# A change to a kernel

A Trainium2 kernel in raw Bass. Each change is traced through the code before it is run; then its result is given, and at the end why.

## The inputs

From the reference program:

~~~python
D_MODEL = 1024
BATCH = 1
SEQ = 256
DEPTH = 1
DEC_BATCH = 1
DEC_SEQ = 64
PAST_LEN = 512
CHUNK = 64
EPS = 1e-6
D_S5 = 512
S5_GROUP = 16
S5_GROUPS = D_S5 // S5_GROUP
S5_STATE = 64
ML_HEADS = 4
ML_HEAD_DIM = 128
D_ML = ML_HEADS * ML_HEAD_DIM
N_EXPERTS = 32
TOP_K = 4
D_FF = 1024
SWIGLU_LIMIT = 7.0
SWIGLU_ALPHA = 1.702
MOE_BLOCK = 128
D_IN = D_S5 + 4 * D_ML + 2 * ML_HEADS + 2 * D_MODEL
kernel_name = 'hybrid_s5_mlstm_moe_stream_step'
~~~

The reference program's inputs, by name, type and shape:

~~~text
x_prompt: float32 [1, 256, 1024]
x_sample: float32 [1, 64, 1024]
state_s5_re: float32 [1, 1, 32, 64]
state_s5_im: float32 [1, 1, 32, 64]
state_ml_C: float32 [1, 1, 4, 128, 128]
state_ml_n: float32 [1, 1, 4, 128]
state_ml_m: float32 [1, 1, 4]
norm_mix: float32 [1, 1024]
w_in: float32 [1, 1024, 4616]
b_ig: float32 [1, 4]
b_fg: float32 [1, 4]
s5_a_re: float32 [1, 32, 64]
s5_a_im: float32 [1, 32, 64]
s5_log_dt: float32 [1, 32]
s5_b_re: float32 [1, 32, 64, 16]
s5_b_im: float32 [1, 32, 64, 16]
s5_c_re: float32 [1, 32, 16, 64]
s5_c_im: float32 [1, 32, 16, 64]
s5_d: float32 [1, 512]
w_s5_glu: float32 [1, 512, 2048]
ml_gn: float32 [1, 512]
w_ml_out: float32 [1, 512, 1024]
w_out: float32 [1, 1024, 1024]
norm_moe: float32 [1, 1024]
w_router: float32 [1, 1024, 32]
b_router: float32 [1, 32]
w_gate_up: float32 [1, 32, 1024, 2048]
b_gate_up: float32 [1, 32, 2048]
w_down: float32 [1, 32, 1024, 1024]
b_down: float32 [1, 32, 1024]
norm_final: float32 [1024]
~~~

## The kernel

This version passes the check below. Parts that the changes do not touch are left out, as marked.

~~~python
from contextlib import ExitStack
import numpy as np
import concourse.bass as bass
from concourse import mybir
P = 128
ALU = mybir.AluOpType
ACT = mybir.ActivationFunctionType
AX_X = mybir.AxisListType.X
F32 = mybir.dt.float32
BF16 = mybir.dt.bfloat16
I32 = mybir.dt.int32
U32 = mybir.dt.uint32
D = 1024
DK = D // P
TP, TS = 256, 64
T = TP + TS
TILES = [(0, 128), (128, 128), (256, 64)]
CH = 64
NC = T // CH
NCP = TP // CH
DS5, S5G, S5C, S5P = 512, 32, 16, 64
NJ = S5G * S5P // P
H, HD = 4, 128
NE, TOPK, FF = 32, 4, 1024
FK = FF // P
SLOT = 64
MAXB = -(-T // SLOT)
EPS = 1e-6
LIMIT, ALPHA = 7.0, 1.702
# ... lines 30 to 37 left out
C_ID, C_TRI, C_ONE, C_SLOT, C_EXP = 0, 128, 256, 384, 512
# ... lines 39 to 41 left out
CHUNK = 2048
GU_CHUNKS, DN_CHUNKS = DK, FK // 2
CHUNKS = GU_CHUNKS + DN_CHUNKS
def shape_constants():
    c = np.zeros((P, C_ALL), np.float32)
    r = np.arange(P)
# ... lines 48 to 54 stand in the diff
    for par in range(2):
# ... lines 56 to 60 left out
def hybrid_stream_step(nc, a, out):
    with ExitStack() as ctx:
        def sb(name, shape, dt=F32):
            return ctx.enter_context(nc.sbuf_tensor(name, shape, dt))
        sems = {}
        def S(name):
            if name not in sems:
                sems[name] = ctx.enter_context(nc.semaphore(name))
            return sems[name]
        class Order:
            def __init__(self, eng, name):
                self.eng, self.sem, self.count = eng, S(name), 0
            def start(self, ins):
                self.count += 1
                ins.then_inc(self.sem, 1)
            def wait(self):
                self.eng.wait_ge(self.sem, self.count)
# ... lines 78 to 81 left out
        m2 = sb("m2", [P, 12288])
        acc = sb("acc", [P, 3, D])
        xnT = sb("xnT", [P, DK, T])
        uT = sb("uT", [P, 4, T])
        oT = sb("oT", [P, 4, T])
# ... lines 87 to 90 left out
        st = sb("st", [P, 24])
        tab = sb("tab", [P, NE, 6])
        sm = sb("sm", [P, 640])
        rm = sb("rm", [H, T])
# ... lines 95 to 102 stand in the diff
            n = len(t.shape)
            if n == 2:
                return t[:, :]
            names = " ".join("abcde"[:n - 1])
            return t.rearrange(f"p {names} -> p ({names})")
        def cut(ap, *dims):
            names = "abcde"[:len(dims)]
            return ap.rearrange(f"p ({' '.join(names)}) -> p {' '.join(names)}", **dict(zip(names, dims)))
# ... lines 111 to 113 left out
            def take(self, *dims):
                n = int(np.prod(dims))
                self.at += n
                assert self.at <= self.end
                return cut(self.buf[:, self.at - n:self.at], *dims) if len(dims) > 1 else self.buf[:, self.at - n:self.at]
# ... lines 119 to 143 left out
        prm = w.take(20, P)[0:NJ]
        (A_RE, A_IM, H0R, H0I, DAI, RED, MAG, COS, SIN, FR, FI, X0, X1, X2, DEN, LDT) = range(16)
# ... lines 146 to 149 left out
        gS, gM = gates[:, 0], gates[:, 1]
        wr = cut(m2[:, 0:3 * CHUNK], 3, CHUNK)
        w = Space(m2, 3 * CHUNK)
        xn = w.take(3, D)
        w = Space(m2, 3 * CHUNK)
        ttmp = [w.take(NJ // 2, P), w.take(NJ // 2, P)]
# ... lines 156 to 165 stand in the diff
        hb = w.take(FK, 2, SLOT)
        osb = w.take(2 * 512)
        xeT, sg, hT = w.take(DK, SLOT), w.take(FK, SLOT), w.take(FK, SLOT)
# ... lines 169 to 171 left out
        cur = w.take(6)
# ... lines 173 to 184 stand in the diff
        pcol = w.take(7, NJ)
# ... lines 186 to 193 left out
        msk = w.take(3, NE)
        tk = w.take(NE)
# ... lines 196 to 219 left out
        for g, dmas in enumerate(groups):
            total[g % 3] += 16 * len(dmas)
# ... lines 222 to 230 stand in the diff
        for j in range(NJ + 2):
            if j < NJ:
                plan[S5_AT + j].append(("s5_in", j))
            if j >= 2:
                plan[S5_AT + j].append(("s5_out", j - 2))
        for c in range(NC):
# ... lines 237 to 248 stand in the diff
        block = ctx.enter_context(nc.Block())
        def expert_chunk(eng, c, e):
            dst = ring[:, c * CHUNK:(c + 1) * CHUNK]
            if c < GU_CHUNKS:
                src = a["w_gate_up"][0, bass.ds(e, 1), c * P:(c + 1) * P, :].rearrange("a p n -> p (a n)")
            else:
                k = 2 * (c - GU_CHUNKS)
                src = a["w_down"][0, bass.ds(e, 1), k * P:(k + 2) * P, :].rearrange("a (k p) n -> p (a k) n", p=P)
                dst = cut(dst, 2, D)
            eng.dma_start(dst, src).then_inc(S(f"w_landed{c}"), 16)
        @block.sync
        def _(sp):
            for i, (t0, n) in enumerate(TILES):
                sp.dma_start(acc[0:n, i, :], x_rows[i]).then_inc(S(f"x_landed{i}"), 16)
            sp.dma_start(cst[:, :], a["consts"][:, 0:C_KEEP]).then_inc(S("cst_landed"), 16)
            for g, dmas in enumerate(groups):
                if g >= 3:
                    sp.wait_ge(S("group_used"), g - 2)
                for kk, c0, src in dmas:
                    dst = cut(wr[:, g % 3], kk, CHUNK // kk)[:, :, c0:c0 + src.shape[2]]
                    sp.dma_start(dst, src).then_inc(S(f"slot_landed{g % 3}"), 16)
                if g == 23:
                    sp.wait_ge(S("hT_read"), NC)
                    sp.wait_ge(S("cn_ready"), NC)
# ... lines 273 to 279 stand in the diff
                        expert_chunk(sp, c, 0)
                if g == 26:
# ... lines 282 to 288 stand in the diff
            with sp.Fori(1, NE) as e:
                before = sp.value_load(cum[0:1, bass.ds(e, 1)], min_val=1, max_val=NE * MAXB)
                for c in range(CHUNKS):
                    sp.wait_ge(S("chunks_used"), before * CHUNKS + (c + 1))
                    expert_chunk(sp, c, e)
            for i, (t0, n) in enumerate(TILES):
                sp.wait_ge(S("y_ready"), i + 1)
                sp.dma_start(y_rows[i], acc[0:n, i, :]).then_inc(S("y_stored"), 16)
            sp.wait_ge(S("y_stored"), 48)
        @block.tensor
        def _(pe):
            def turn(dst, src, n):
                return pe.transpose(dst, src, ident[0:n, 0:n])
# ... lines 302 to 314 stand in the diff
                pe.sem_inc(S("group_used"), 1)
            def s5_columns(_):
# ... lines 317 to 320 left out
            def gate_rows(_):
# ... lines 322 to 325 left out
            def biases(_):
# ... lines 327 to 330 left out
            def state_in(_):
# ... lines 332 to 411 left out
            def chunk(c):
# ... lines 413 to 420 left out
                mm.then_inc(S("a_done"), 1)
                if c > 0:
                    if c < NCP:
                        pe.wait_ge(S("cn_ready"), c)
                    state = cn[:, c % 2] if c < NCP else cn0
                    for h in range(H):
                        mm = pe.matmul(two(4, h, CH), qT[:, h, c * CH:(c + 1) * CH], state[:, h, :], start=True, stop=True)
# ... lines 428 to 434 stand in the diff
            def turn_chunk(c):
                pe.wait_ge(S("hn_ready"), c + 1)
                for h in range(H):
# ... lines 438 to 444 stand in the diff
                    turn(psum[:, 6, h * P:(h + 1) * P], cn[:, s, h, 0:HD], P)
                turn(psum[0:H, 7, 0:P], cn[:, s, :, HD], P).then_inc(S("co_done"), 1)
            def s5_out_states(_):
                pe.wait_ge(S("fin_ready"), 2 * NJ)
                pe.wait_ge(S("hT_read"), NC)
# ... lines 450 to 452 left out
            steps = dict(s5_columns=s5_columns, gate_rows=gate_rows, biases=biases, state_in=state_in,
                         c_matrix=c_matrix, b_matrix=b_matrix, row_columns=row_columns, decay_matrix=decay_matrix,
                         s5_in=s5_in, s5_out=s5_out, natural=natural, scores=scores, chunk=chunk, turn=turn_chunk,
                         states_out=states_out, s5_out_states=s5_out_states)
# ... lines 457 to 466 left out
            for j in range(T_GLU):
                project(j, j // 2, DK, xnT, (j % 2) * P)
                if j % 2 == 1:
                    group_used(j)
# ... lines 471 to 485 stand in the diff
                project(j, G_ML + i // 4, 4, oT, (i % 4) * P)
                if i % 4 == 3:
                    group_used(j)
            pe.wait_ge(S("mix_ready"), 8)
            j = T_OUT
# ... lines 491 to 499 stand in the diff
                group_used(j - 1)
# ... lines 501 to 507 stand in the diff
                pe.wait_ge(S("xmT_ready"), i + 1)
                for k in range(DK):
# ... lines 510 to 513 left out
            for i, (t0, n) in enumerate(TILES):
                for b in range(i + 1):
                    nb = TILES[b][1]
                    before = cst[0:nb, C_TRI:C_TRI + n] if b == i else ones[0:nb, 0:n]
                    pe.matmul(psum[0:n, 4, i * NE:(i + 1) * NE], before, msk[0:nb, b, :], start=(b == 0), stop=(b == i))
            for b in range(3):
# ... lines 520 to 537 stand in the diff
                    for i in range(3):
# ... lines 539 to 541 left out
                mm.then_inc(S("gathered"), 1)
            def combine(g):
                pe.wait_ge(S("osb_ready"), 2 * g + 2)
                pe.wait_ge(S("pt_ready"), g + 1)
                for i, (t0, n) in enumerate(TILES):
                    for hf in range(2):
# ... lines 548 to 554 stand in the diff
                first = pe.value_load(cum[0:1, bass.ds(e, 1)], min_val=0, max_val=NE * MAXB)
                end = pe.value_load(cum[0:1, bass.ds(e + 1, 1)], min_val=1, max_val=NE * MAXB)
                with pe.Fori(first, end) as g:
                    pe.wait_ge(S("xe_ready"), g + 1)
                    pe.wait_ge(S("gus_ready"), 2 * g + 2)
                    for c in range(GU_CHUNKS):
# ... lines 561 to 566 left out
                        mm.then_inc(S("chunks_used"), 1)
                    gather(g + 1)
                    pe.wait_ge(S("gus_ready"), 2 * g + 4)
                    pe.wait_ge(S("osb_ready"), 2 * g + 2)
                    for m in range(FK):
                        mm = turn(psum[:, DN + m // 4, (m % 4) * P:(m % 4 + 1) * P], gus[:, m * P:(m + 1) * P], P)
                        if m % 4 == 3:
                            mm.then_inc(S("turned"), 1)
                    combine(g)
                    pe.wait_ge(S("pw_ready"), g + 1)
# ... lines 577 to 582 stand in the diff
                        for hf in range(2):
# ... lines 584 to 590 stand in the diff
        @block.scalar
        def _(act):
# ... lines 593 to 598 left out
            for n, x in ((A_RE, a["s5_a_re"][0]), (A_IM, a["s5_a_im"][0]), (H0R, a["state_s5_re"][0, 0]), (H0I, a["state_s5_im"][0, 0])):
                act.dma_start(prm[:, n, :], by_tile(x)).then_inc(S("prm_landed"), 16)
# ... lines 601 to 620 left out
            act.dma_start(n0n, a["state_ml_n"][0, 0]).then_inc(S("c0_landed"), 16)
# ... lines 622 to 634 stand in the diff
                act.sem_inc(S(name), 1)
            def gate_rows(_):
# ... lines 637 to 640 left out
                act.sem_inc(S("gate_rows"), 1)
# ... lines 642 to 644 left out
            def biases(_):
                act.wait_ge(S("bgT"), 1)
                nc.scalar.copy(flat(bg[:, :, :, :]), psum[:, 3, :]).then_inc(S("bg_ready"), 1)
            def state_in(_):
# ... lines 649 to 651 left out
            def c_matrix(_):
# ... lines 653 to 702 left out
            for j in range(T_GLU):
# ... lines 704 to 729 left out
                for step, n in plan[j]:
                    if step in steps:
                        steps[step](n)
# ... lines 733 to 754 stand in the diff
                nc.scalar.activation(f8[:, 4:8], t8[:, 0:4], ACT.Exp, bias=f8[:, 8:9], accum_out=f8[:, 9:10]).then_inc(S("top_exp"), 1)
            act.wait_ge(S("cum_ready"), 1)
            with act.Fori(0, NE) as e:
                first = act.value_load(cum[0:1, bass.ds(e, 1)], min_val=0, max_val=NE * MAXB)
                end = act.value_load(cum[0:1, bass.ds(e + 1, 1)], min_val=1, max_val=NE * MAXB)
                with act.Fori(first, end) as g:
                    act.wait_ge(S("chunks_used"), CHUNKS * g + (CHUNKS + GU_CHUNKS))
                    act.wait_ge(S("turned"), 2 * g + 2)
                    for hf in range(2):
                        nc.scalar.copy(gus[:, hf * 512:(hf + 1) * 512], psum[:, GU + hf, :]).then_inc(S("gus_ready"), 1)
                    for hf in range(2):
                        act.wait_ge(S("clamped"), 2 * g + hf + 1)
                        nc.scalar.activation(sg[:, 4 * hf:4 * hf + 4, :], hb[:, 4 * hf:4 * hf + 4, 0, :], ACT.Sigmoid,
                                             scale=ALPHA).then_inc(S("sg_ready"), 1)
                    act.wait_ge(S("chunks_used"), CHUNKS * g + 2 * CHUNKS)
                    act.wait_ge(S("combined"), 6 * g + 6)
# ... lines 771 to 777 stand in the diff
            act.wait_ge(S("states_stored"), 160)
        def angles(eng, do, part):
# ... lines 780 to 798 left out
        def _(pool):
# ... lines 800 to 835 left out
            def chunk(c):
                if c == 0:
                    pool.wait_ge(S("nat_read"), 2 * NC)
# ... lines 839 to 845 left out
            steps = dict(s5_in=s5_in, natural=natural, chunk=chunk)
            for j in range(T_ML):
# ... lines 848 to 884 stand in the diff
                    pool.wait_ge(S("gathered"), g + 1)
                    pool.sem_inc(S("pool_go"), 1)
                    for i in range(3):
# ... lines 888 to 899 stand in the diff
        @block.vector
        def _(dve):
            v = nc.vector
            do = Order(dve, "dve_order")
            def inverse_rms(i, n, k):
                dve.wait_ge(S("ss"), 3 * k + i + 1)
                v.tensor_scalar(st[0:n, 3 + i:4 + i], st[0:n, i:i + 1], 1.0 / D, EPS, ALU.mult, ALU.add).then_inc(S("ms"), 1)
                dve.wait_ge(S("rms"), 3 * k + i + 1)
                do(v.reciprocal(st[0:n, 9 + i:10 + i], st[0:n, 6 + i:7 + i]))
                return st[0:n, 9 + i:10 + i]
            for i, (t0, n) in enumerate(TILES):
                inv = inverse_rms(i, n, 0)
# ... lines 912 to 915 left out
            for i, (t0, n) in enumerate(TILES):
                dve.wait_ge(S("xT"), i + 1)
                src = cut(flat(psum[:, 2 + 2 * i:4 + 2 * i, :]), DK, P)[:, :, 0:n]
# ... lines 919 to 924 left out
            v.tensor_tensor(cut(q(X0), 2, S5P), cut(q(A_RE), 2, S5P), dt, ALU.mult).then_inc(S("dar"), 1)
# ... lines 926 to 931 left out
            do(v.tensor_scalar(q(RED), q(RED), PI_IN, -PI_IN, ALU.min, ALU.max))
# ... lines 933 to 940 stand in the diff
            do(v.tensor_tensor(q(X2), q(A_IM), q(A_IM), ALU.mult))
# ... lines 942 to 953 left out
            def s5_columns(_):
                dve.wait_ge(S("prmT"), 1)
                v.tensor_copy(flat(pcol), psum[:, 2, 0:7 * NJ]).then_inc(S("pcol_ready"), 1)
# ... lines 957 to 963 left out
                for par in range(2):
                    s, c = slice(64 * par, 64 * par + 64), slice(S5C * par, S5C * par + S5C)
# ... lines 966 to 971 stand in the diff
                dve.wait_ge(S("gate_rows"), 1)
# ... lines 973 to 988 left out
            def state_in(_):
                pass
            def decay_matrix(h):
# ... lines 992 to 1032 left out
            def chunk(c):
# ... lines 1034 to 1054 left out
                dve.sem_inc(S("cn_ready"), 1)
# ... lines 1056 to 1074 left out
                do.wait()
                dve.sem_inc(S("hn_ready"), 1)
            def turn(c):
                dve.wait_ge(S("hT_done"), c + 1)
                for h in range(H):
                    o = oT[:, h, c * CH:(c + 1) * CH]
                    do.start(v.scalar_tensor_tensor(out=o, in0=psum[:, 2, h * CH:(h + 1) * CH], scalar=vc[:, 12 + h:13 + h],
# ... lines 1082 to 1088 stand in the diff
                if p == 0:
# ... lines 1090 to 1098 stand in the diff
                        steps[step](n)
                if j >= T_GLU and j % 2 == 1:
                    glu((j - T_GLU) // 2)
            dve.wait_ge(S("glu_done"), 8)
# ... lines 1103 to 1133 stand in the diff
                dve.wait_ge(S("logits"), i + 1)
                do(v.tensor_tensor(lg, psum[0:n, i, 0:NE], brt[0:n, :], ALU.add))
# ... lines 1136 to 1139 left out
                dve.sem_inc(S("top_ready"), 1)
                m = msk[0:n, i, :]
                do(v.tensor_scalar(m, exps[0:n, :], f8[:, 0:1], None, ALU.is_equal))
# ... lines 1143 to 1149 stand in the diff
                do(v.reciprocal(f8[:, 10:11], f8[:, 9:10]))
                do(v.tensor_scalar(f8[:, 11:15], f8[:, 4:8], f8[:, 10:11], None, ALU.mult))
                for k in range(TOPK):
                    dst = tk[0:n, :] if k else lg
# ... lines 1154 to 1182 stand in the diff
            def add(g, k):
                i, hf = k // 2, k % 2
                n = TILES[i][1]
                dve.wait_ge(S("combined"), 6 * g + (k + 1))
                x = acc[0:n, i, hf * 512:(hf + 1) * 512]
                v.tensor_tensor(x, x, psum[0:n, CB + hf, :], ALU.add).then_inc(S("added"), 1)
            x_columns(0)
            with dve.Fori(0, NE) as e:
                first = dve.value_load(cum[0:1, bass.ds(e, 1)], min_val=0, max_val=NE * MAXB)
                end = dve.value_load(cum[0:1, bass.ds(e + 1, 1)], min_val=1, max_val=NE * MAXB)
                with dve.Fori(first, end) as g:
# ... lines 1194 to 1203 left out
                    for hf in range(2):
                        m4 = slice(4 * hf, 4 * hf + 4)
                        add(g, hf)
                        dve.wait_ge(S("sg_ready"), 2 * g + (hf + 1))
                        v.tensor_tensor(sg[:, m4], hb[:, m4, 0, :], sg[:, m4], ALU.mult).then_inc(S("swished"), 1)
                        dve.wait_ge(S("swished"), 2 * g + (hf + 1))
                        dve.wait_ge(S("up_clamped"), 2 * g + (hf + 1))
# ... lines 1211 to 1213 left out
                        add(g, k)
# ... lines 1215 to 1226 stand in the diff
_INS = ["x_prompt", "x_sample", "state_s5_re", "state_s5_im", "state_ml_C", "state_ml_n", "state_ml_m",
# ... lines 1228 to 1247 left out
~~~

## The check

Each version is built for the chip and then run in the instruction-level simulator with its race detector on. The run must end, and the outputs must be finite and agree with the reference within bounds. A version can fail by a data race, a semaphore race, a deadlock, NaN or inf, wrong values, a read of memory that it has not written, or a refusal by the build. The simulator fills memory that was never written with NaN and refuses most reads of bytes that still belong to an earlier tile.

## Change 1, to the kernel above

~~~diff
--- before.py
+++ after.py
@@ -48,7 +48,7 @@
     c[:, C_ID:C_ID + P] = np.eye(P)
     c[:, C_TRI:C_TRI + P] = r[:, None] < r[None, :]
     c[:, C_ONE:C_ONE + P] = 1.0
-    c[:, C_SLOT:C_SLOT + P] = (r % SLOT)[None, :]
+    c[:, C_SLOT:C_SLOT + P] = (r % SLOT + 1)[None, :]
     c[:, C_EXP:C_EXP + NE] = np.arange(NE)[None, :]
     s = np.arange(CH)
     c[:CH, C_CAUSAL:C_CAUSAL + CH] = np.where(s[:, None] <= s[None, :], 0.0, -1e30)
@@ -95,8 +95,9 @@
         cum = sb("cum", [1, NE + 1], I32)
         cumf = sb("cumf", [1, 4, NE + 1])
         psum = ctx.enter_context(nc.psum_tensor("psum", [P, 8, 512], F32))
-        PJ = [psum[:, 0], psum[:, 1]]
+        PJ = [psum[:, 0], psum[:, 1], psum[:, 4], psum[:, 5]]
         GU, DN, XB, PTB, CB = 0, 2, 4, 5, 6
+        XT = (2, 6, 4)
         ident = cst[:, C_ID:C_ID + P]
         ones = cst[:, C_ONE:C_ONE + P]
         def flat(t):
@@ -156,10 +157,11 @@
         btmp2 = w.take(4, NJ, S5C)
         w = Space(m2, 3 * CHUNK)
         kn = w.take(NC, H, HD)[0:CH]
+        WT_AT = w.at
         wt = w.take(H, NC, CH)[0:CH]
         cn = w.take(2, H, HD + 1)
         cn0 = w.take(H, HD + 1)
-        gtmp = m2[:, m2.shape[1] - T:]
+        gtmp = [m2[:, m2.shape[1] - T:], m2[:, WT_AT:WT_AT + T]]
         vn = cut(flat(acc[:, :, :])[0:CH, 0:NC * H * (HD + 1)], NC, H, HD + 1)
         w = Space(m2, 0, 3 * CHUNK)
         gus = w.take(2 * 512)
@@ -173,12 +175,14 @@
         w = Space(m2, 3 * CHUNK)
         parts = cut(w.take(3 * 3 * D // 2).bitcast(BF16), 3, 3, D)
         nmb = w.take(D)
-        square1 = cut(m2[:, CHUNK:CHUNK + 3 * D], 3, D)
+        rest = cut(m2[:, CHUNK:CHUNK + 3 * D], 3, D)
         square2 = cut(m2[:, 0:3 * D], 3, D)
         nfb = flat(uT[:, :, :])[:, 0:D]
+        bdn = flat(oT[:, :, :])[0:3 * NE, 0:D]
         w = Space(flat(gates[:, :, :, :]))
         xm = w.take(3, D)
-        bdn, gT = w.take(D)[0:NE], w.take(T)[0:NE]
+        bd3 = cut(w.take(D // 2).bitcast(BF16), 1, D)[0:3 * NE, 0]
+        sel = cut(w.take(NE * SLOT // 2).bitcast(BF16), NE, SLOT)[0:3 * NE]
         wrt = w.take(DK, NE)
         brt = w.take(NE)
         w = Space(sm)
@@ -222,9 +226,11 @@
             landed.append(total[g % 3])
         G_IN, G_GLU, G_ML, G_OUT = 0, 18, 22, 24
         T_GLU, T_ML, T_OUT = 36, 52, 60
-        S5_AT, ML_AT = 9, 28
+        def bank(j):
+            return PJ[j % 2] if j < T_GLU else PJ[j % 4]
+        S5_AT, ML_AT = 9, 27
         plan = {j: [] for j in range(T_ML)}
-        for j, step in ((2, "s5_columns"), (3, "gate_rows"), (4, "biases"), (4, "state_in"), (5, "c_matrix"),
+        for j, step in ((2, "s5_columns"), (3, "gate_rows"), (3, "tables"), (4, "biases"), (4, "state_in"), (5, "c_matrix"),
                         (6, "b_matrix"), (7, "row_columns")):
             plan[j].append((step, 0))
         plan[8] += [("decay_matrix", h) for h in range(H)]
@@ -237,12 +243,10 @@
             plan[17 + c].append(("natural", c))
         for h in range(H):
             plan[22 + h].append(("scores", h))
-        for c in range(NCP):
+        for c in range(NC):
             plan[ML_AT + 2 * c].append(("chunk", c))
             plan[ML_AT + 2 * c + 2].append(("turn", c))
-        plan[36] += [("states_out", 0)]
-        plan[37] += [("chunk", NCP)]
-        plan[39] += [("turn", NCP)]
+        plan[38] += [("states_out", 0)]
         plan[40] += [("states_out", 1), ("s5_out_states", 0)]
         for j in plan:
             plan[j].sort(key=lambda s: s[0] == "chunk")
@@ -273,7 +277,11 @@
                     sp.wait_ge(S("co_read"), 4)
                     for i, (t0, n) in enumerate(TILES):
                         sp.dma_start(acc[0:n, i, :], x_rows[i]).then_inc(S("res_landed"), 16)
-                    sp.dma_start(nmb, a["norm_moe"][0:1, :].to_broadcast([P, D])).then_inc(S("nmb_landed"), 16)
+                    sp.dma_start(nmb, a["norm_moe"][0:1, :].to_broadcast([P, D])).then_inc(S("res_landed"), 16)
+                if g == 25:
+                    sp.wait_ge(S("pj_done"), T_OUT)
+                    for q in range(3):
+                        sp.dma_start(bdn[q * NE:(q + 1) * NE, :], a["b_down"][0]).then_inc(S("bdn_landed"), 16)
                 if g >= 24:
                     sp.wait_ge(S("states_stored"), 160)
                     for c in range((g - 24) * 3, (g - 23) * 3):
@@ -282,7 +290,6 @@
                     sp.wait_ge(S("mix_ready"), 8)
                     sp.dma_start(wrt, a["w_router"][0].rearrange("(k p) e -> p k e", p=P)).then_inc(S("wrt_landed"), 16)
                     sp.dma_start(brt, a["b_router"][0:1, :].to_broadcast([P, NE])).then_inc(S("wrt_landed"), 16)
-                    sp.dma_start(bdn, a["b_down"][0]).then_inc(S("bdn_landed"), 16)
             sp.wait_ge(S("pj_done"), 72)
             sp.dma_start(nfb, a["norm_final"].rearrange("(a d) -> a d", a=1).to_broadcast([P, D])).then_inc(S("nfb_landed"), 16)
             sp.wait_ge(S("cum_ready"), 1)
@@ -302,13 +309,15 @@
             def head(h, n):
                 c = C_HEAD - C_KEEP + h * P
                 return cst2[0:H, c:c + n]
+            def last_read(j):
+                return j // 2 if j < T_GLU + 2 else j // 2 - 1
             def project(j, g, kk, rhs, col):
                 pe.wait_ge(S(f"slot_landed{g % 3}"), landed[g])
                 if j >= 2:
-                    pe.wait_ge(S(f"pj_free{j % 2}"), j // 2)
+                    pe.wait_ge(S(f"pj_free{j % 2}"), last_read(j))
                 w = cut(wr[:, g % 3], kk, CHUNK // kk)
                 for k in range(kk):
-                    mm = pe.matmul(PJ[j % 2][:, 0:T], w[:, k, col:col + P], rhs[:, k, :], start=(k == 0), stop=(k == kk - 1))
+                    mm = pe.matmul(bank(j)[:, 0:T], w[:, k, col:col + P], rhs[:, k, :], start=(k == 0), stop=(k == kk - 1))
                 mm.then_inc(S("pj_done"), 1)
             def group_used(j):
                 pe.wait_ge(S("pj_done"), j + 1)
@@ -428,7 +437,7 @@
                     mm.then_inc(S("b_done"), 1)
                 pe.wait_ge(S("vw_ready"), c + 1)
                 if c == NCP:
-                    pe.wait_ge(S("co_read"), 2)
+                    pe.wait_ge(S("cn_ready"), c)
                 for h in range(H):
                     mm = pe.matmul(two(6, h, P), kn[:, c, h, :], vw[:, h, :], start=True, stop=True)
                 mm.then_inc(S("u_done"), 1)
@@ -438,7 +447,7 @@
                     mm = turn(psum[:, 2, h * CH:(h + 1) * CH], hn[:, h, :], CH)
                 mm.then_inc(S("hT_done"), 1)
             def states_out(s):
-                pe.wait_ge(S("cn_ready"), NCP + s)
+                pe.wait_ge(S("cn_ready"), NC)
                 if s == 1:
                     pe.wait_ge(S("co_read"), 2)
                 for h in range(H):
@@ -471,15 +480,19 @@
                 if j == 2:
                     pe.wait_ge(S("cst2_landed"), 16)
                 for step, i in plan[j]:
-                    steps[step](i)
+                    if step in steps:
+                        steps[step](i)
             pe.wait_ge(S("gelu_ready"), 4)
             for i in range(16):
                 j = T_GLU + i
+                if i == 2:
+                    pe.wait_ge(S("cn_ready"), NC)
                 project(j, G_GLU + i // 4, 4, uT, (i % 4 // 2) * P + (i % 2) * 256)
                 if i % 4 == 3:
                     group_used(j)
                 for step, n in plan[j]:
-                    steps[step](n)
+                    if step in steps:
+                        steps[step](n)
             pe.wait_ge(S("hT_read"), NC)
             for i in range(8):
                 j = T_ML + i
@@ -491,9 +504,9 @@
             for g in range(G_OUT, G_OUT + 4):
                 pe.wait_ge(S(f"slot_landed{g % 3}"), landed[g])
                 for i, (t0, n) in enumerate(TILES):
-                    pe.wait_ge(S(f"pj_free{j % 2}"), j // 2)
+                    pe.wait_ge(S(f"pj_free{j % 2}"), last_read(j))
                     for k in range(DK):
-                        mm = pe.matmul(PJ[j % 2][0:n, 0:256], gS[:, k, t0:t0 + n], cut(wr[:, g % 3], DK, 256)[:, k, :],
+                        mm = pe.matmul(bank(j)[0:n, 0:256], gS[:, k, t0:t0 + n], cut(wr[:, g % 3], DK, 256)[:, k, :],
                                        start=(k == 0), stop=(k == DK - 1))
                     mm.then_inc(S("pj_done"), 1)
                     j += 1
@@ -501,7 +514,7 @@
             for i, (t0, n) in enumerate(TILES):
                 pe.wait_ge(S("xm_ready"), i + 1)
                 for k in range(DK):
-                    mm = turn(psum[:, 2 + 2 * i + k // 4, (k % 4) * P:(k % 4) * P + n], xm[0:n, i, k * P:(k + 1) * P], n)
+                    mm = turn(psum[:, XT[i] + k // 4, (k % 4) * P:(k % 4) * P + n], xm[0:n, i, k * P:(k + 1) * P], n)
                 mm.then_inc(S("xmT"), 1)
             pe.wait_ge(S("wrt_landed"), 32)
             for i, (t0, n) in enumerate(TILES):
@@ -520,18 +533,6 @@
                 nb = TILES[b][1]
                 mm = pe.matmul(psum[0:1, 3, 0:NE], ones[0:nb, 0:1], msk[0:nb, b, :], start=(b == 0), stop=(b == 2))
             mm.then_inc(S("ranks"), 1)
-            pe.wait_ge(S("tab_ready"), 3)
-            for i, (t0, n) in enumerate(TILES):
-                mm = turn(psum[0:NE, 5, t0:t0 + n], tab[0:n, :, 3 + i], n)
-            mm.then_inc(S("gTp"), 1)
-            pe.wait_ge(S("gT_ready"), 1)
-            pe.wait_ge(S("bdn_landed"), 16)
-            for i, (t0, n) in enumerate(TILES):
-                for hf in range(2):
-                    if i > 0:
-                        pe.wait_ge(S("bias_added"), 2 * i + hf - 1)
-                    pe.matmul(psum[0:n, 6 + hf, :], gT[:, t0:t0 + n], bdn[:, hf * 512:(hf + 1) * 512],
-                              start=True, stop=True).then_inc(S("bias_mm"), 1)
             def gather(g):
                 pe.wait_ge(S("p_ready"), g + 1)
                 for k in range(DK):
@@ -548,7 +549,8 @@
                         pe.wait_ge(S("added"), 6 * g + 2 * i + hf + 1)
                         pe.matmul(psum[0:n, CB + hf, :], pt[:, t0:t0 + n], osb[:, hf * 512:(hf + 1) * 512],
                                   start=True, stop=True).then_inc(S("combined"), 1)
-            pe.wait_ge(S("parts_ready"), 3)
+            pe.wait_ge(S("sel_ready"), 3)
+            pe.wait_ge(S("parts_ready"), 4)
             gather(0)
             pe.wait_ge(S("cum_ready"), 1)
             with pe.Fori(0, NE) as e:
@@ -577,6 +579,9 @@
                     for i, (t0, n) in enumerate(TILES):
                         mm = turn(psum[:, PTB, t0:t0 + n], pw[0:n, i, :], n)
                     mm.then_inc(S("pt_done"), 1)
+                    for hf in range(2):
+                        pe.matmul(psum[0:SLOT, DN + hf, :], sel[:, bass.ds(e, 1), :].rearrange("p o s -> p (o s)"),
+                                  bd3[:, hf * 512:(hf + 1) * 512], start=True, stop=False, skip_group_check=True)
                     pe.wait_ge(S("hT_ready"), 2 * g + 2)
                     for c in range(DN_CHUNKS):
                         pe.wait_ge(S(f"w_landed{GU_CHUNKS + c}"), 16 * e + 16)
@@ -584,7 +589,7 @@
                             for k in range(2):
                                 base = (GU_CHUNKS + c) * CHUNK + k * D + hf * 512
                                 mm = pe.matmul(psum[64 * k:64 * k + 64, DN + hf, :], hT[:, 2 * c + k, :], ring[:, base:base + 512],
-                                               start=(c == 0), stop=(c == DN_CHUNKS - 1))
+                                               start=(c == 0 and k == 1), stop=(c == DN_CHUNKS - 1), skip_group_check=True)
                         mm.then_inc(S("chunks_used"), 1)
             blocks = pe.value_load(cum[0:1, NE:NE + 1], min_val=1, max_val=NE * MAXB)
             combine(blocks)
@@ -622,13 +627,13 @@
             act.wait_ge(S("prm_landed"), 80)
             nc.scalar.activation(prm[:, LDT, 2:4], prm[:, LDT, 0:2], ACT.Exp).then_inc(S("dt_ready"), 1)
             act.wait_ge(S("dar"), 1)
-            nc.scalar.activation(prm[:, MAG, :], prm[:, X0, :], ACT.Exp).then_inc(S("mag"), 1)
+            nc.scalar.activation(prm[:, MAG, :], prm[:, X0, :], ACT.Exp).then_inc(S("sincos"), 1)
             act.wait_ge(S("reduced"), 1)
             nc.scalar.activation(prm[:, SIN, :], prm[:, RED, :], ACT.Sin).then_inc(S("sincos"), 1)
             nc.scalar.activation(prm[:, COS, :], prm[:, X2, :], ACT.Sin).then_inc(S("sincos"), 1)
             def evac(j, dst, func=ACT.Copy, scale=1.0):
                 act.wait_ge(S("pj_done"), j + 1)
-                nc.scalar.activation(dst, PJ[j % 2][:, 0:T], func, scale=scale).then_inc(S(f"pj_free{j % 2}"), 1)
+                nc.scalar.activation(dst, bank(j)[:, 0:T], func, scale=scale).then_inc(S(f"pj_free{j % 2}"), 1)
             def publish(j, name):
                 act.wait_ge(S("pj_free0"), j // 2 + 1)
                 act.wait_ge(S("pj_free1"), (j + 1) // 2)
@@ -733,22 +738,32 @@
             for i in range(16):
                 j = T_GLU + i
                 if i % 2 == 1:
-                    if i > 1:
-                        act.wait_ge(S("glu_done"), i // 2)
-                    evac(j, gtmp, ACT.Sigmoid)
+                    if i == 3:
+                        act.wait_ge(S("a_done"), NC)
+                    if i > 3:
+                        act.wait_ge(S("glu_done"), i // 2 - 1)
+                    evac(j, gtmp[i // 2 % 2], ACT.Sigmoid)
                 for step, n in plan[j]:
                     if step in steps:
                         steps[step](n)
+            act.wait_ge(S("mix_ready"), 8)
+            for q in range(3):
+                r32 = slice(q * NE, (q + 1) * NE)
+                nc.scalar.copy(sel[r32], ident[r32, r32][:, :, None].to_broadcast([NE, NE, SLOT])).then_inc(S("sel_ready"), 1)
+            def middle(i, n):
+                act.wait_ge(S("rest"), i + 1)
+                nc.scalar.copy(parts[0:n, 1, i, :], rest[0:n, i, :]).then_inc(S("mid_ready"), 1)
+            act.wait_ge(S("zeros_set"), 1)
             for i, (t0, n) in enumerate(TILES):
                 act.wait_ge(S("x1_ready"), i + 1)
-                nc.scalar.activation(square1[0:n, i, :], acc[0:n, i, :], ACT.Square, accum_out=st[0:n, i:i + 1]).then_inc(S("ss"), 1)
+                nc.scalar.activation(rest[0:n, i, :], acc[0:n, i, :], ACT.Square, accum_out=st[0:n, i:i + 1]).then_inc(S("ss"), 1)
                 act.wait_ge(S("ms"), 4 + i)
                 nc.scalar.activation(st[0:n, 6 + i:7 + i], st[0:n, 3 + i:4 + i], ACT.Sqrt).then_inc(S("rms"), 1)
-            for i, (t0, n) in enumerate(TILES):
                 act.wait_ge(S("xm_ready"), i + 1)
-                nc.scalar.copy(parts[0:n, 0, i, :], xm[0:n, i, :]).then_inc(S("rounded"), 1)
-                act.wait_ge(S("rest"), i + 1)
-                nc.scalar.copy(parts[0:n, 1, i, :], gus[0:n, :]).then_inc(S("rounded"), 1)
+                nc.scalar.copy(parts[0:n, 0, i, :], xm[0:n, i, :]).then_inc(S("hi_ready"), 1)
+                if i > 0:
+                    middle(i - 1, P)
+            middle(2, TS)
             for i, (t0, n) in enumerate(TILES):
                 act.wait_ge(S("top_ready"), i + 1)
                 _, t8, _, f8 = (x[0:n] for x in top[i])
@@ -771,7 +786,7 @@
                     for hf in range(2):
                         nc.scalar.copy(osb[:, hf * 512:(hf + 1) * 512], psum[:, DN + hf, :]).then_inc(S("osb_ready"), 1)
             for i, (t0, n) in enumerate(TILES):
-                act.wait_ge(S("acc_ready"), 1)
+                act.wait_ge(S("acc_ready"), i + 1)
                 nc.scalar.activation(square2[0:n, i, :], acc[0:n, i, :], ACT.Square, accum_out=st[0:n, i:i + 1]).then_inc(S("ss"), 1)
                 act.wait_ge(S("ms"), 7 + i)
                 nc.scalar.activation(st[0:n, 6 + i:7 + i], st[0:n, 3 + i:4 + i], ACT.Sqrt).then_inc(S("rms"), 1)
@@ -848,37 +863,43 @@
                 for step, n in plan[j]:
                     if step in steps:
                         steps[step](n)
-            pool.wait_ge(S("group_used"), 28)
             pool.wait_ge(S("cn_ready"), NC)
             pool.wait_ge(S("hT_read"), NC)
             pool.wait_ge(S("co_read"), 4)
+            pool.wait_ge(S("mix_ready"), 8)
             for q in range(3):
                 do(nc.gpsimd.memset(parts[64:128, q, 2, :], 0.0))
-            do(nc.gpsimd.memset(tab[:, :, 0:3], -1.0))
-            do(nc.gpsimd.memset(tab[:, :, 3:6], 0.0))
-            pool.sem_inc(S("tab_set"), 1)
-            for i, (t0, n) in enumerate(TILES):
-                pool.wait_ge(S("rounded"), 2 * i + 1)
-                nc.gpsimd.tensor_tensor(gus[0:n, :], xm[0:n, i, :], parts[0:n, 0, i, :], ALU.subtract).then_inc(S("rest"), 1)
-                pool.wait_ge(S("rounded"), 2 * i + 2)
-                do(nc.gpsimd.tensor_tensor(gus[0:n, :], gus[0:n, :], parts[0:n, 1, i, :], ALU.subtract))
-                do(nc.gpsimd.tensor_copy(parts[0:n, 2, i, :], gus[0:n, :]))
-                pool.sem_inc(S("parts_ready"), 1)
+            pool.sem_inc(S("zeros_set"), 1)
+            do(nc.gpsimd.memset(tab[:, :, :], 0.0))
+            pool.sem_inc(S("zeros_set"), 1)
+            pool.wait_ge(S("bdn_landed"), 48)
+            do(nc.gpsimd.tensor_copy(bd3, bdn))
+            for q in (1, 2):
+                for part in range(1, q + 1):
+                    r32 = slice(q * NE, (q + 1) * NE)
+                    do(nc.gpsimd.tensor_tensor(bdn[r32], bdn[r32], bd3[r32], ALU.subtract))
+                    do(nc.gpsimd.tensor_copy(bd3[r32], bdn[r32]))
+            pool.sem_inc(S("parts_ready"), 1)
+            for i, (t0, n) in enumerate(TILES):
+                pool.wait_ge(S("mid_ready"), i + 1)
+                nc.gpsimd.tensor_tensor(parts[0:n, 2, i, :], rest[0:n, i, :], parts[0:n, 1, i, :], ALU.subtract).then_inc(S("parts_ready"), 1)
+            pool.wait_ge(S("parts_ready"), 4)
+            pool.wait_ge(S("group_used"), 28)
             do(nc.gpsimd.memset(osb, 0.0))
             do(nc.gpsimd.memset(pt, 0.0))
             pool.sem_inc(S("osb_ready"), 2)
             pool.sem_inc(S("pt_ready"), 1)
             pool.sem_inc(S("cur_set"), 1)
-            for name, n in (("added", 2), ("gus_ready", 2), ("turned", 2), ("gathered", 1), ("pt_done", 1), ("chunks_used", CHUNKS)):
+            for name, n in (("added", 2), ("gus_ready", 2), ("turned", 2), ("gathered", 1), ("pt_done", 1), ("pool_pw", 3), ("chunks_used", CHUNKS)):
                 pool.sem_inc(S(name), n)
-            pool.wait_ge(S("tab_ready"), 3)
             pool.wait_ge(S("cum_ready"), 1)
+            pool.wait_ge(S("slots_ready"), 1)
             with pool.Fori(0, NE) as e:
                 first = pool.value_load(cum[0:1, bass.ds(e, 1)], min_val=0, max_val=NE * MAXB)
                 end = pool.value_load(cum[0:1, bass.ds(e + 1, 1)], min_val=1, max_val=NE * MAXB)
                 pool.wait_ge(S("cur_set"), first + e + 1)
                 pool.sem_inc(S("pool_go"), 1)
-                nc.gpsimd.tensor_copy(cur, tab[:, bass.ds(e, 1), :].rearrange("p a b -> p (a b)")).then_inc(S("cur_set"), 1)
+                nc.gpsimd.tensor_copy(cur[:, 0:3], tab[:, bass.ds(e, 1), 0:3].rearrange("p a b -> p (a b)")).then_inc(S("cur_set"), 1)
                 with pool.Fori(first, end) as g:
                     ts = nc.gpsimd.tensor_scalar
                     pool.wait_ge(S("cur_set"), g + e + 2)
@@ -888,12 +909,17 @@
                         ts(pb[:, i, :], cst[:, C_SLOT:C_SLOT + SLOT], cur[:, i:i + 1], None, ALU.is_equal).then_inc(S("pool_p"), 1)
                     pool.wait_ge(S("pool_p"), 3 * g + 3)
                     pool.sem_inc(S("p_ready"), 1)
+                    pool.wait_ge(S("gates_tab"), 1)
+                    pool.wait_ge(S("pool_pw"), 3 * g + 3)
+                    pool.sem_inc(S("pool_go"), 1)
+                    nc.gpsimd.tensor_copy(cur[:, 3:6], tab[:, bass.ds(e, 1), 3:6].rearrange("p a b -> p (a b)")).then_inc(S("gates_in"), 1)
+                    pool.wait_ge(S("gates_in"), g + 1)
                     pool.wait_ge(S("pt_done"), g + 1)
                     pool.sem_inc(S("pool_go"), 1)
                     for i in range(3):
                         ts(pw[:, i, :], cst[:, C_SLOT:C_SLOT + P], cur[:, i:i + 1], cur[:, 3 + i:4 + i],
                            ALU.is_equal, ALU.mult).then_inc(S("pool_pw"), 1)
-                    pool.wait_ge(S("pool_pw"), 3 * g + 3)
+                    pool.wait_ge(S("pool_pw"), 3 * g + 6)
                     pool.sem_inc(S("pw_ready"), 1)
                     ts(cur[:, 0:3], cur[:, 0:3], float(SLOT), None, ALU.subtract).then_inc(S("cur_set"), 1)
             pool.sem_inc(S("p_ready"), 1)
@@ -933,8 +959,7 @@
             do(v.scalar_tensor_tensor(out=q(X2), in0=q(RED), scalar=-1.0, in1=q(RED), op0=ALU.mult, op1=ALU.min))
             do(v.tensor_scalar(q(X2), q(X2), TWO_PI / 4, None, ALU.add))
             dve.sem_inc(S("reduced"), 1)
-            dve.wait_ge(S("sincos"), 2)
-            dve.wait_ge(S("mag"), 1)
+            dve.wait_ge(S("sincos"), 3)
             do(v.tensor_tensor(q(X0), q(MAG), q(COS), ALU.mult))
             do(v.tensor_tensor(q(X1), q(MAG), q(SIN), ALU.mult))
             do(v.tensor_tensor(q(DEN), q(A_RE), q(A_RE), ALU.mult))
@@ -966,6 +991,7 @@
                     do(v.tensor_tensor(bpad[s, 0, :, c], btmp2[s, 0], btmp2[s, 1], ALU.subtract))
                     do(v.tensor_tensor(bpad[s, 1, :, c], btmp2[s, 2], btmp2[s, 3], ALU.add))
                 dve.sem_inc(S("bpad_ready"), 1)
+            def tables(_):
                 angles(v, do, 0)
                 dve.sem_inc(S("table_ready"), 1)
             def gate_rows(_):
@@ -1082,7 +1108,7 @@
                                                     in1=o, op0=ALU.mult, op1=ALU.mult))
                 do.wait()
                 dve.sem_inc(S("hT_read"), 1)
-            steps = dict(s5_columns=s5_columns, gate_rows=gate_rows, decay_matrix=decay_matrix,
+            steps = dict(s5_columns=s5_columns, gate_rows=gate_rows, tables=tables, decay_matrix=decay_matrix,
                          s5_in=s5_in, s5_out=s5_out, scores=scores, chunk=chunk, turn=turn)
             def glu(p):
                 j = T_GLU + 2 * p
@@ -1090,9 +1116,10 @@
                     dve.wait_ge(S("gates_ready"), 1)
                 dve.wait_ge(S("pj_done"), j + 1)
                 dve.wait_ge(S("pj_free1"), j // 2 + 1)
-                v.tensor_tensor(gtmp, PJ[0][:, 0:T], gtmp, ALU.mult).then_inc(S("pj_free0"), 1)
+                sg_ = gtmp[p % 2]
+                v.tensor_tensor(sg_, bank(j)[:, 0:T], sg_, ALU.mult).then_inc(S("pj_free0"), 1)
                 dve.wait_ge(S("pj_free0"), j // 2 + 1)
-                v.tensor_tensor(gS[:, p, :], gS[:, p, :], gtmp, ALU.mult).then_inc(S("glu_done"), 1)
+                v.tensor_tensor(gS[:, p, :], gS[:, p, :], sg_, ALU.mult).then_inc(S("glu_done"), 1)
             for j in range(T_ML):
                 for step, n in plan[j]:
                     if step in steps:
@@ -1103,31 +1130,38 @@
             for i in range(DK):
                 j = T_ML + i
                 dve.wait_ge(S("pj_done"), j + 1)
-                if i > 0:
-                    dve.wait_ge(S("mix_ready"), i)
-                v.tensor_tensor(gtmp, PJ[j % 2][:, 0:T], gM[:, i, :], ALU.mult).then_inc(S(f"pj_free{j % 2}"), 1)
+                if i > 1:
+                    dve.wait_ge(S("mix_ready"), i - 1)
+                v.tensor_tensor(gtmp[i % 2], bank(j)[:, 0:T], gM[:, i, :], ALU.mult).then_inc(S(f"pj_free{j % 2}"), 1)
                 dve.wait_ge(S(f"pj_free{j % 2}"), j // 2 + 1)
-                v.tensor_tensor(gS[:, i, :], gS[:, i, :], gtmp, ALU.add).then_inc(S("mix_ready"), 1)
-            dve.wait_ge(S("res_landed"), 48)
+                v.tensor_tensor(gS[:, i, :], gS[:, i, :], gtmp[i % 2], ALU.add).then_inc(S("mix_ready"), 1)
+            dve.wait_ge(S("res_landed"), 64)
+            def first_rest(i, n):
+                dve.wait_ge(S("hi_ready"), i + 1)
+                v.tensor_tensor(rest[0:n, i, :], xm[0:n, i, :], parts[0:n, 0, i, :], ALU.subtract).then_inc(S("rest"), 1)
             for gg in range(4):
                 for i, (t0, n) in enumerate(TILES):
                     j = T_OUT + 3 * gg + i
                     dve.wait_ge(S("pj_done"), j + 1)
                     x = acc[0:n, i, 256 * gg:256 * gg + 256]
-                    v.tensor_tensor(x, x, PJ[j % 2][0:n, 0:256], ALU.add).then_inc(S(f"pj_free{j % 2}"), 1)
+                    v.tensor_tensor(x, x, bank(j)[0:n, 0:256], ALU.add).then_inc(S(f"pj_free{j % 2}"), 1)
                     dve.wait_ge(S(f"pj_free{j % 2}"), j // 2 + 1)
                     if gg == 3:
                         dve.sem_inc(S("x1_ready"), 1)
-            dve.wait_ge(S("nmb_landed"), 16)
-            for i, (t0, n) in enumerate(TILES):
-                inv = inverse_rms(i, n, 1)
-                v.scalar_tensor_tensor(out=xm[0:n, i, :], in0=acc[0:n, i, :], scalar=inv, in1=nmb[0:n, :],
-                                       op0=ALU.mult, op1=ALU.mult).then_inc(S("xm_ready"), 1)
+                        inv = inverse_rms(i, n, 1)
+                        if i == 0:
+                            dve.wait_ge(S("group_used"), 28)
+                        v.scalar_tensor_tensor(out=xm[0:n, i, :], in0=acc[0:n, i, :], scalar=inv, in1=nmb[0:n, :],
+                                               op0=ALU.mult, op1=ALU.mult).then_inc(S("xm_ready"), 1)
+                        if i > 0:
+                            first_rest(i - 1, P)
             for i, (t0, n) in enumerate(TILES):
                 dve.wait_ge(S("xmT"), i + 1)
-                src = cut(flat(psum[:, 2 + 2 * i:4 + 2 * i, :]), DK, P)[:, :, 0:n]
+                src = cut(flat(psum[:, XT[i]:XT[i] + 2, :]), DK, P)[:, :, 0:n]
                 v.tensor_copy(xnT[:, :, t0:t0 + n], src).then_inc(S("xmT_ready"), 1)
+            first_rest(2, TS)
             exps = cst[:, C_EXP:C_EXP + NE]
+            do(v.memset(cumf[:, 2, 0:1], 0.0))
             dve.wait_ge(S("wrt_landed"), 32)
             for i, (t0, n) in enumerate(TILES):
                 lg, t8, i8, f8 = (x[0:n] for x in top[i])
@@ -1143,7 +1177,21 @@
                 for k in range(1, TOPK):
                     do(v.scalar_tensor_tensor(out=m, in0=exps[0:n, :], scalar=f8[:, k:k + 1], in1=m, op0=ALU.is_equal, op1=ALU.add))
                 dve.sem_inc(S("mask_ready"), 1)
-            dve.wait_ge(S("tab_set"), 1)
+            dve.wait_ge(S("ranks"), 1)
+            cnt = psum[0:1, 3, 0:NE]
+            do(v.tensor_scalar(cumf[:, 0, 1:], cnt, float(SLOT), 1.0, ALU.is_gt, ALU.add))
+            for b in range(2, MAXB):
+                do(v.scalar_tensor_tensor(out=cumf[:, (b - 1) % 2, 1:], in0=cnt, scalar=float(b * SLOT), in1=cumf[:, b % 2, 1:],
+                                          op0=ALU.is_gt, op1=ALU.add))
+            do(v.tensor_tensor_scan(cumf[:, 2, 1:], ones[0:1, 0:NE], cumf[:, (MAXB - 2) % 2, 1:], 0.0, ALU.mult, ALU.add))
+            do(v.tensor_copy(cum[:, :], cumf[:, 2, :]))
+            dve.sem_inc(S("cum_ready"), 1)
+            dve.wait_ge(S("zeros_set"), 2)
+            for i, (t0, n) in enumerate(TILES):
+                do.start(v.scalar_tensor_tensor(out=tab[0:n, :, i], in0=psum[0:n, 4, i * NE:(i + 1) * NE], scalar=1.0, in1=msk[0:n, i, :],
+                                                op0=ALU.add, op1=ALU.mult))
+            do.wait()
+            dve.sem_inc(S("slots_ready"), 1)
             for i, (t0, n) in enumerate(TILES):
                 lg, t8, i8, f8 = (x[0:n] for x in top[i])
                 dve.wait_ge(S("top_exp"), i + 1)
@@ -1154,29 +1202,7 @@
                     do(v.tensor_scalar(dst, exps[0:n, :], f8[:, k:k + 1], f8[:, 11 + k:12 + k], ALU.is_equal, ALU.mult))
                     if k:
                         do(v.tensor_tensor(lg if k < TOPK - 1 else tab[0:n, :, 3 + i], lg, tk[0:n, :], ALU.add))
-            dve.wait_ge(S("ranks"), 1)
-            cnt = psum[0:1, 3, 0:NE]
-            do(v.tensor_scalar(cumf[:, 0, 1:], cnt, float(SLOT), 1.0, ALU.is_gt, ALU.add))
-            for b in range(2, MAXB):
-                do(v.scalar_tensor_tensor(out=cumf[:, (b - 1) % 2, 1:], in0=cnt, scalar=float(b * SLOT), in1=cumf[:, b % 2, 1:],
-                                          op0=ALU.is_gt, op1=ALU.add))
-            do(v.memset(cumf[:, 2, 0:1], 0.0))
-            do(v.tensor_tensor_scan(cumf[:, 2, 1:], ones[0:1, 0:NE], cumf[:, (MAXB - 2) % 2, 1:], 0.0, ALU.mult, ALU.add))
-            do(v.tensor_copy(cum[:, :], cumf[:, 2, :]))
-            dve.sem_inc(S("cum_ready"), 1)
-            for i, (t0, n) in enumerate(TILES):
-                do(v.scalar_tensor_tensor(out=tk[0:n, :], in0=psum[0:n, 4, i * NE:(i + 1) * NE], scalar=1.0, in1=msk[0:n, i, :],
-                                          op0=ALU.add, op1=ALU.mult))
-                do(v.tensor_scalar(tab[0:n, :, i], tk[0:n, :], 1.0, None, ALU.subtract))
-                dve.sem_inc(S("tab_ready"), 1)
-            dve.wait_ge(S("gTp"), 1)
-            v.tensor_copy(gT, psum[0:NE, 5, 0:T]).then_inc(S("gT_ready"), 1)
-            for i, (t0, n) in enumerate(TILES):
-                for hf in range(2):
-                    dve.wait_ge(S("bias_mm"), 2 * i + hf + 1)
-                    x = acc[0:n, i, hf * 512:(hf + 1) * 512]
-                    v.tensor_tensor(x, x, psum[0:n, 6 + hf, :], ALU.add).then_inc(S("bias_added"), 1)
-            dve.wait_ge(S("bias_added"), 6)
+            dve.sem_inc(S("gates_tab"), 1)
             def x_columns(g):
                 dve.wait_ge(S("gathered"), g + 2)
                 v.tensor_copy(flat(xeT), psum[:, XB, :]).then_inc(S("xe_ready"), 1)
@@ -1215,12 +1241,16 @@
                     dve.wait_ge(S("pt_done"), g + 2)
                     v.tensor_copy(pt, psum[:, PTB, 0:T]).then_inc(S("pt_ready"), 1)
             blocks = dve.value_load(cum[0:1, NE:NE + 1], min_val=1, max_val=NE * MAXB)
-            for k in range(6):
-                add(blocks, k)
-            dve.wait_ge(S("added"), 6 * blocks + 8)
-            dve.sem_inc(S("acc_ready"), 1)
             dve.wait_ge(S("nfb_landed"), 16)
-            for i, (t0, n) in enumerate(TILES):
+            def last_adds(i):
+                add(blocks, 2 * i)
+                add(blocks, 2 * i + 1)
+                dve.wait_ge(S("added"), 6 * blocks + (2 * i + 4))
+                dve.sem_inc(S("acc_ready"), 1)
+            last_adds(0)
+            for i, (t0, n) in enumerate(TILES):
+                if i < 2:
+                    last_adds(i + 1)
                 inv = inverse_rms(i, n, 2)
                 v.scalar_tensor_tensor(out=acc[0:n, i, :], in0=acc[0:n, i, :], scalar=inv, in1=nfb[0:n, :],
                                        op0=ALU.mult, op1=ALU.mult).then_inc(S("y_ready"), 1)
~~~

### Trace

1. Hunks in order.
 - C_SLOT becomes r%64+1.
 - PJ gains banks 4, 5. XT=(2,6,4).
 - gtmp becomes a pair; the second lies at WT_AT, over `wt`.
 - square1 becomes `rest`. bdn moves to oT as 96 rows; bd3 and sel (bf16) go in gates; gT goes.
 - bank(j) is added, ML_AT is 27, and step "tables" is added. Chunk 4 joins the chunk loop; states_out 0 moves to 38.
 - SP: nmb counts in res_landed, and bdn loads at g 25.
 - PE: last_read, chunk NCP waits on cn_ready, the bias matmul moves into each block (DN banks), and the old bias block goes.
 - ACT: MAG increments sincos; gtmp alternation, sel copies, middle().
 - Pool: zeros_set, bd3 parts, gates_in.
 - DVE: glu, mix, early norm, the tab order, last_adds.

2. Slot tables. tab[:, :, i] = (rank+1)*mask, and 0 stands for absent. C_SLOT runs 1..64, so rank 0 matches 1. After one block 64 is subtracted: rank 64 gives 65-64=1, and absent gives -64. Rows past 64 in tile 2 keep the memset 0 and match nothing. Closed.

3. bank(j) and pj_free. For j≥36 the banks are 0,1,4,5 by j%4. j=36 uses bank 0, last used by 34; j=37 uses bank 1, last used by 35. last_read(36)=18 and last_read(37)=18 cover 34 and 35, since each parity has 18 evacuations by then. j=38 uses bank 4, whose earlier users include chunk steps, and waits 38//2-1=18. j=40 uses bank 0, last used by 36: pj_free0 must reach 19, and 40//2-1=19. j=41 waits 19 on pj_free1, which includes 37. For T_OUT 60, last_read=29 means evacuation of 56 (the 29th even). Closed.

4. Are banks 4 and 5 free of chunk work at j=38? Chunks sit at 27,29,31,33,35 and turns at 29 to 37. Chunk uses `two(4, h, CH)` for b and `two(6, h, P)` for u. The wait is `if i == 2: pe.wait_ge(S("cn_ready"), NC)`. DVE increments cn_ready inside chunk, before more work ending in hn_ready, and that later work may read banks 4,5. Its lines (1056 to 1074) are left out. DVE runs in order: chunk 4 finishes at j=35 on DVE. PE's turn(4) at 37 waits `hn_ready, c + 1` = 5, issued after project(37) and before project(38). In-order issue on PE means project 38 follows it, so chunk readers have ended. states_out reads banks 6 and 7, away from 4 and 5. Closed.

5. Chunk 4: c == NCP waits cn_ready 4, then writes bank 6 after chunk 3's read. states_out(0) at 38 waits cn_ready NC=5 and writes banks 6,7. cn[:, c%2] for states: slot s holds prompt or sample state. s=0 was written by the chunk giving the prompt state (chunk 3) and s=1 by chunk 4, or per hidden lines. Before, chunk NCP ran after states_out 0 without rewriting the saved slot, since slots are two. For chunk 4 before: it waited co_read 2, which guarded bank 6. If chunk c writes cn[(c+1)%2], chunk 3 writes cn[0], chunk 4 writes cn[1]: s=0 is prompt and s=1 is sample, distinct. Closed on printed lines.

6. DVE with chunk 4 at 35: `plan[j].sort` places chunk last, so turn(3) at 35 runs first. On PE at 35 the same. turn 4 at 37 reads bank 2. s5_out runs to 9+17=26, before 27 starts chunks. "natural" for c runs 17..21, scores 22..25. Pool's chunk runs by the same plan. Could PE's project(36) stall in a circle? project(36) needs pj_free0 18, given by ACT evac 34, whose predecessors in ACT are chunk steps at 33. ACT chunk 4 at 35 needs PE chunk 4 at 35. gelu_ready 4 comes before. No cycle.

7. gtmp. gtmp[1] at WT_AT overlaps wt: 320 of 4*5*64=1280 columns. ACT writes gtmp[1] at i=3 (p=1), after `act.wait_ge(S("a_done"), NC)`. a_done is incremented by the chunk matmul reading wt; a_done=5 means chunk 4's wt read is done, unless a later consumer such as denominators reads wt; vw and kn are named separately. Rows 64-127 at WT_AT were kn/wt's `[0:CH]` complement, earlier btmp2 and such, long consumed. gtmp[0] sits in the tail of m2, as before.
 i=5 writes gtmp[0], waiting glu_done 1: p=0 done. i=7 waits 2: p=1. Good.
 Mix: i writes gtmp[i%2] waiting mix_ready i-1, covering step i-2. i=0 follows glu_done 8. Good.

8. glu reads `bank(j)` with j=36+2p: 36→0, 38→4. ACT evac 37→1, 39→5. pj_free0 counts are as before. Good.

9. ACT evac at i=3 (j=39) waits a_done 5, given by PE at 35. No cycle.

10. sincos now counts MAG, SIN, COS all on ACT, waited to 3, the total. MAG is followed by a wait on `reduced`, from DVE. Closed.

11. "tables" at j=3: table_ready moves one step later. Pool does `angles` part 1 elsewhere, and the consumers from s5_in 9 on come later. On DVE sort keeps gate_rows then tables, while gate_rows waits `gate_rows` from ACT at its step 3, which needs PE and the `bcol` DMAs. Does `tables` write memory that a gate_rows/state_in staging uses? The table buffer lines are unseen; DVE order holds it before step 5.

12. oT reuse. bdn loads at g=25 after pj_done 60, all ML projections through j=59, which are oT's last readers. SP at g=25 waits 60; PE needs groups 24 (already issued) only later. g=25 waits group_used 23 too. group 25 is issued before this block. group_used 24 at j=59. Good. Does `if g >= 24` also wait states_stored: unchanged. Rows 0..95, D=1024 ≤ 4*320=1280. Good.

13. bd3 and sel lie in gates. gates is [P,2,8,320]=5120 columns, with gS at 0..2559 and gM at 2560..5119. xm takes 0..3071. bd3 takes 512: 3072..3583. sel takes 32*64/2=1024: 3584..4607. wrt 256: 4608..4863. brt 32: 4895. Fits. bd3 and sel lie in gM, last read at mix_ready 8. sel waits mix_ready 8 on ACT; Pool waits mix_ready 8. xm overlaps gS, read by the output projections: DVE waits group_used 28 before xm. Deadlock check: i=0, gg=3 is j=69; group_used 28 needs j=70,71 done. project 71 needs pj_free1 ≥ last_read(71)=34, the evacuation of 67; 70 needs pj_free0 34, evacuation of 66. DVE has evacuated through 69. No cycle.

14. The output tail. j=70 uses bank 4 and j=71 bank 5; XT[2]=4 is written after xm_ready 3, which DVE issues after evacuating 71. Tile 0 uses banks 2,3 and tile 1 banks 6,7. Logits use banks 0,1,2 after xmT_ready. gather(0) writes XB=4 after p_ready 1, which Pool gives after slots_ready, hence after the rank reads in bank 4. Closed. `rest` covers 2048..5119 (slots 1,2); at x1_ready 1 only group 27 (slot 0) is in use.

15. ACT/DVE interleave. ACT trip 1 does hi(1), then middle(0) waiting rest 1; DVE gives it after hi_ready 1. middle(2) waits rest 3, which DVE issues after the xmT copies. No cycle. DVE waits ss before overwriting rest with the subtraction. parts_ready reaches 1+3=4. parts spans 6144..10751, over gtmp[1] at 8704; its writers follow mix_ready 8.

16. Bias matmul into DN before `hT_ready`: has DVE finished reading the transposes? With 2 preset and 6g earlier, four adds of block g are done; adds 2 and 3 follow both `up_clamped` waits on DVE. So DN is read. ACT's osb copies of the previous block are covered by osb_ready 2g+2. Start=True clears quadrants 0,1; c=0,k=0 adds, while k=1 starts on quadrants 2,3 only, since the Trainium skill's PSUM page makes the zero region bank × written quadrants. Bias enters rows 0..63 once and is weighted by the gate through pt. sel is one-hot over three bf16 parts, so values match.

17. Pool gates: pool_pw preset 3, wait 3g+3 before the copy, 3g+6 after. gates_in g+1. cur_set counts 1+e+first. Consistent.

18. Tail: acc_ready i+1 follows added 6b+2i+4, with the final total 6b+8. square2[0] covers gus and square2[1] covers hb, both finished; square2[2] covers osb (2048..3071) and waits acc_ready 3, after the last combine. Closed.

19. Forecast. The riskiest new access is the early bias write to DN, closed by added 6g+6. Residual doubt sits in the unseen chunk(0) guards at 27 and the scratch under the moved tables step. The printed lines show no fault, so a pass is expected.

Verdict before the run: it passes the check (chance of passing: 77 in 100).

### Result

The version passed the check.

## Why change 1 passed

A near version failed with a data race:

~~~text
RaceCondition: Single-core race (core 0)
WRITE(m2) without proper synchronization with prior op READ(m2) which is DVE instruction #422, but this WRITE is only synchronized with DVE instructions through #419.
Prior Instruction I-3428 : DVE TensorTensor wait:S[pj_free0]>=20 out=[dt.float32@gates_set+320:[[5120, 128], [1, 320]]] in=[dt.float32@gates_set+320:[[5120, 128], [1, 320]], dt.float32@m2_set+8704:[[12288, 128], [1, 320]]] op=AluOpType.mult  update:S[glu_done]++1
Current Instruction I-2511 :  PL Memset wait:S[pool_order]>=137 out=[dt.bfloat16@m2_set+1590272:[[24576, 64], [1, 1024]]] mode=Const constant=0  update:S[pool_order]++1
~~~

From that version to this one:

~~~diff
--- before.py
+++ after.py
@@ -98,4 +98,5 @@
         PJ = [psum[:, 0], psum[:, 1], psum[:, 4], psum[:, 5]]
         GU, DN, XB, PTB, CB = 0, 2, 4, 5, 6
+        XT = (2, 6, 4)
         ident = cst[:, C_ID:C_ID + P]
         ones = cst[:, C_ONE:C_ONE + P]
@@ -514,5 +515,5 @@
                 pe.wait_ge(S("xm_ready"), i + 1)
                 for k in range(DK):
-                    mm = turn(psum[:, 2 + 2 * i + k // 4, (k % 4) * P:(k % 4) * P + n], xm[0:n, i, k * P:(k + 1) * P], n)
+                    mm = turn(psum[:, XT[i] + k // 4, (k % 4) * P:(k % 4) * P + n], xm[0:n, i, k * P:(k + 1) * P], n)
                 mm.then_inc(S("xmT"), 1)
             pe.wait_ge(S("wrt_landed"), 32)
@@ -866,4 +867,5 @@
             pool.wait_ge(S("hT_read"), NC)
             pool.wait_ge(S("co_read"), 4)
+            pool.wait_ge(S("mix_ready"), 8)
             for q in range(3):
                 do(nc.gpsimd.memset(parts[64:128, q, 2, :], 0.0))
@@ -872,5 +874,4 @@
             pool.sem_inc(S("zeros_set"), 1)
             pool.wait_ge(S("bdn_landed"), 48)
-            pool.wait_ge(S("mix_ready"), 8)
             do(nc.gpsimd.tensor_copy(bd3, bdn))
             for q in (1, 2):
@@ -1157,5 +1158,5 @@
             for i, (t0, n) in enumerate(TILES):
                 dve.wait_ge(S("xmT"), i + 1)
-                src = cut(flat(psum[:, 2 + 2 * i:4 + 2 * i, :]), DK, P)[:, :, 0:n]
+                src = cut(flat(psum[:, XT[i]:XT[i] + 2, :]), DK, P)[:, :, 0:n]
                 v.tensor_copy(xnT[:, :, t0:t0 + n], src).then_inc(S("xmT_ready"), 1)
             first_rest(2, TS)
~~~

The tightest place is the m2 scratch shared by the second gate buffer and `parts`. `WT_AT` is 6144 + 5·4·128 = 8704, so `gtmp[1]` covers columns 8704 to 9023. The memset of `parts[64:128, q, 2, :]` at q = 1 starts 5120 bf16 elements past 6144, also column 8704, and covers 512 fp32 columns.

The message names exactly this pair. The DVE multiply of `gS[:, p, :]` by `sg_` at p = 1 (`gates_set+320`, input `m2_set+8704`) meets the Pool memset. Its offset 1590272 is partition 64 of 24576 elements plus 17408, which is fp32 column 8704.

In the near version the memsets followed only `cn_ready`, `hT_read` and `co_read`, and `mix_ready` was waited on after them. DVE signals the last `hT_read` in its step 37, before that glu read. The passing version puts `pool.wait_ge(S("mix_ready"), 8)` in front of the memsets. The eighth increment belongs to the DVE add that reads `gtmp[7 % 2]`, the last use of the buffer, and DVE's earlier reads are complete by then. The deciding rule comes from the message and the code: an overwrite on another engine needs a wait that covers the last read.

The trace in hindsight. The forecast was right. Step 15 decided it: "parts spans 6144..10751, over gtmp[1] at 8704; its writers follow mix_ready 8" is the overlap in the message and the order that keeps it safe. Step 19 ranked the early bias write to DN as riskiest instead, without returning to this overlap. Steps 4, 5, 6, 7, 11 and 16 rest partly on left-out lines: chunk reads, the `cn` slot index, the last reader of `wt`, the tables scratch and the clamps. The pass settles, for the simulator, the doubts about chunk guards and tables scratch raised in step 19. It does not settle them for the chip.

To carry over. When a change gives a second scratch buffer an address inside memory that a later phase reuses, compute both ranges in columns and check that every first writer of that phase, memsets on other engines included, waits for the last reader of the new buffer.
